# A change to a kernel

A Trainium2 kernel in Tile. Each change is traced through the code before it is run; then its result is given, and at the end why.

## The inputs

From the reference program:

~~~python
D_MODEL = 1024
BATCH = 1
SEQ = 2048
DEPTH = 1
HEAD_DIM = 64
DIL_PAIRS = ((128, 1), (512, 4), (2048, 16))
DIL_HEADS_PER_GROUP = 4
DIL_HEADS = DIL_HEADS_PER_GROUP * len(DIL_PAIRS)
DIL_WIDTH = DIL_HEADS * HEAD_DIM
DIL_OUT_WIDTH = DIL_HEADS_PER_GROUP * HEAD_DIM
SWA_WINDOW = 128
SWA_Q_HEADS = 8
SWA_KV_HEADS = 2
SWA_Q_WIDTH = SWA_Q_HEADS * HEAD_DIM
SWA_KV_WIDTH = SWA_KV_HEADS * HEAD_DIM
ROPE_THETA = 500000.0
ROPE_DIM = HEAD_DIM // 4
D_FF = 4 * D_MODEL
BLOCK = 128
EPS = 1e-6
NEG = -1e30
IN_SIZES = (DIL_WIDTH, DIL_WIDTH, DIL_WIDTH, SWA_Q_WIDTH, SWA_KV_WIDTH, SWA_KV_WIDTH, D_MODEL, D_MODEL)
IN_WIDTH = sum(IN_SIZES)
kernel_name = "hybrid_dilated_swa_sink_gated_block"
_drawn_inputs = setup_inputs
def setup_inputs(seed: int = 0) -> dict:
    key = jax.random.key(seed)
    ks = jax.random.split(key, 16)
    f32 = jnp.float32
    def w(k, shape, fan_in):
        return jax.random.normal(k, shape, f32) * (fan_in ** -0.5)
    def gain(k, shape):
        return 1.0 + 0.02 * jax.random.normal(k, shape, f32)
    x = jax.random.normal(ks[0], (BATCH, SEQ, D_MODEL), f32)
    offset = jax.random.randint(ks[1], (BATCH, 1), 0, 1024, dtype=jnp.int32)
    positions = (offset + jnp.arange(SEQ, dtype=jnp.int32)[None, :]).astype(jnp.int32)
    return {
        "x": x,
        "positions": positions,
        "ln1_g": gain(ks[2], (DEPTH, D_MODEL)),
        "w_in": w(ks[3], (DEPTH, D_MODEL, IN_WIDTH), D_MODEL),
        "q_norm_a": gain(ks[4], (DEPTH, HEAD_DIM)),
        "k_norm_a": gain(ks[5], (DEPTH, HEAD_DIM)),
        "q_norm_b": gain(ks[6], (DEPTH, HEAD_DIM)),
        "k_norm_b": gain(ks[7], (DEPTH, HEAD_DIM)),
        "sinks": 0.5 * jax.random.normal(ks[8], (DEPTH, SWA_Q_HEADS), f32),
        "w_branch_a": w(ks[9], (DEPTH, DIL_OUT_WIDTH, D_MODEL), DIL_OUT_WIDTH),
        "w_branch_b": w(ks[10], (DEPTH, SWA_Q_WIDTH, D_MODEL), SWA_Q_WIDTH),
        "w_out": w(ks[11], (DEPTH, D_MODEL, D_MODEL), D_MODEL),
        "ln2_g": gain(ks[12], (DEPTH, D_MODEL)),
        "w_up": w(ks[13], (DEPTH, D_MODEL, D_FF), D_MODEL),
        "w_down": w(ks[14], (DEPTH, D_FF, D_MODEL), D_FF),
    }
def setup_inputs(seed=0):
    import zlib
    import numpy as np
    out = dict(_drawn_inputs(seed))
    spreads = {}
    factors = {'ln1_g': 8.0,
     'q_norm_a': 8.0,
     'k_norm_a': 8.0,
     'q_norm_b': 8.0,
     'k_norm_b': 8.0,
     'sinks': 200.0,
     'ln2_g': 9.308}
    for name, (base, spread) in spreads.items():
        noise = np.random.default_rng([zlib.crc32(name.encode()), seed]).standard_normal(out[name].shape)
        drawn = base * np.exp(spread * noise) if base else spread * noise
        out[name] = __import__('jax').numpy.asarray(drawn.astype(out[name].dtype))
    for name, factor in factors.items():
        out[name] = (out[name] * factor).astype(out[name].dtype)
    return out
~~~

## The kernel

This version passes the check below. Parts that the changes do not touch are left out, as marked.

~~~python
import math
import numpy as np
import concourse.bass as bass
import concourse.tile as tile
from concourse import mybir
from concourse.masks import make_identity
F32 = mybir.dt.float32
F32R = mybir.dt.float32r
BF16 = mybir.dt.bfloat16
I32 = mybir.dt.int32
AF = mybir.ActivationFunctionType
ALU = mybir.AluOpType
AX = mybir.AxisListType.X
PSUM = bass.MemoryType.PSUM
DRAM = bass.MemoryType.DRAM
P = 128
D = 1024
S = 2048
KD = D // P
NB = S // P
HD = 64
HALF = 8
DFF = 4096
FC = 256
EPS = 1e-6
NEG = -1e30
QA, KA, VA, QB, KB, GA, GB = 0, 768, 1536, 2304, 2816, 3072, 4096
ROPE_THETA = 500000.0
RIGHT = "right"
def _two_pi_terms(total, bits, n):
    out, rest = [], total
    for _ in range(n - 1):
        e = math.floor(math.log2(abs(rest))) - (bits - 1)
        t = math.floor(rest / 2.0 ** e) * 2.0 ** e
        out.append(t)
        rest -= t
    out.append(float(np.float32(rest)))
    return out
def hybrid_layer(tc, x, positions, ln1_g, w_in, q_norm_a, k_norm_a, q_norm_b, k_norm_b, sinks,
# ... lines 40 to 45 left out
    const = tc.alloc_tile_pool(name="const", bufs=1)
    rawp = tc.alloc_tile_pool(name="rawp", bufs=3)
    wap = tc.alloc_tile_pool(name="wap", bufs=16)
    hTp = tc.alloc_tile_pool(name="hTp", bufs=1)
    edge = tc.alloc_tile_pool(name="edge", bufs=1, side=RIGHT)
    edge.tile([P, 56], F32, name="edge_pad")
    att = tc.alloc_tile_pool(name="att", bufs=1, side=RIGHT)
    few = tc.alloc_tile_pool(name="few", bufs=1, side=RIGHT)
    psp = tc.alloc_tile_pool(name="psp", bufs=8, space=PSUM)
    dram = tc.alloc_tile_pool(name="scratch", bufs=1, space=DRAM)
    def raw(name):
        return rawp.tile([P, D], F32, tag="raw", name=name)
    def bank(name):
        return psp.tile([P, 512], F32, tag="ps", name=name)
    def T(name, dtype=F32):
        return att.tile([P, 512], dtype, tag="T", bufs=11, name=name)
    def split(hi, lo, src, eng=None):
        nc.scalar.copy(hi, src)
        (eng or nc.vector).tensor_tensor(lo, src, hi, op=ALU.subtract)
    def mm3(out, lhs, rhs, first, last, more=False):
        nc.tensor.matmul(out, lhs[0], rhs[0], start=first, stop=False, skip_group_check=more)
        nc.tensor.matmul(out, lhs[0], rhs[1], start=False, stop=False, skip_group_check=more)
        nc.tensor.matmul(out, lhs[1], rhs[0], start=False, stop=last, skip_group_check=more)
    ident = const.tile([P, P], F32, name="ident")
    make_identity(nc, ident)
    mhalf = const.tile([P, 10], F32, name="mhalf")
    nc.vector.memset(mhalf, -0.5)
    g1T = const.tile([P, KD], F32, name="g1T")
    g2T = const.tile([P, KD], F32, name="g2T")
    sink_b = few.tile([P, 8], F32, name="sink_b")
    nsink_b = few.tile([P, 8], F32, name="nsink_b")
    gains = att.tile([P, 4, HD], F32, name="gains")
    UW = 264
    hT = hTp.tile([P, KD, S], F32, name="hT")
    hT_dram = dram.tile([P, KD, S], F32, name="hT_dram")
    xin = {}
    def load_x(i):
        xin[i] = raw(f"x{i}")
        nc.sync.dma_start(xin[i], x[i * P:(i + 1) * P, :])
    def rms_scale(src, junk, pool, i, tag):
        ss = pool.tile([P, 1], F32, tag="ss", bufs=2, name=f"ss{tag}{i}")
        nc.scalar.activation(junk, src, AF.Square, scale=1.0 / 32.0, accum_out=ss)
        rs = pool.tile([P, 1], F32, tag="rsx", bufs=2, name=f"rsx{tag}{i}")
        nc.gpsimd.tensor_scalar(ss, ss, EPS, None, op0=ALU.add)
        nc.gpsimd.tensor_tensor(rs, ss, mhalf[:, 0:1], op=ALU.pow)
        return rs
    def hpre(i):
        xt = xin[i]
        junk = att.tile([P, D], BF16, tag="T", bufs=11, name=f"junk{i}")
        rs = rms_scale(xt, junk, few, i, "x")
        nc.vector.tensor_scalar(xt, xt, rs, None, op0=ALU.mult)
    def hpost(i):
        xt = xin.pop(i)
        for half in range(2):
            pt = bank(f"hps{i}_{half}")
            ks = slice(4 * half, 4 * half + 4)
            for j in range(4):
                k = 4 * half + j
                nc.tensor.transpose(pt[:, j * P:(j + 1) * P], xt[:, k * P:(k + 1) * P], ident)
            nc.vector.tensor_tensor(hT[:, ks, i * P:(i + 1) * P], pt.rearrange("p (j t) -> p j t", j=4),
                                    g1T[:, ks].unsqueeze(2).broadcast_to([P, 4, P]), op=ALU.mult)
        nc.sync.dma_start(hT_dram[:, :, i * P:(i + 1) * P], hT[:, :, i * P:(i + 1) * P])
    group_w, group_r = {}, {}
    def wa_tiles(g, k):
        group_w[g, k] = [wap.tile([P, 768], F32R, tag="wa", name=f"wa{e}{g}_{k}") for e in "hl"]
        return group_w[g, k]
    def um_raw(name):
        return few.tile([P, 3, UW], F32, tag="um", bufs=2, name=name).rearrange("p a b -> p (a b)")[:, 0:768]
    def load_group_w(g, k, r=None):
        if r is None:
            r = um_raw(f"rw{g}_{k}") if k in (3, 4) else raw(f"rw{g}_{k}")[:, 0:768]
        group_r[g, k] = r
        if g == 3:
            nc.sync.dma_start(r, w_in[k * P:(k + 1) * P, QB:QB + 768])
        else:
            src = w_in[k * P:(k + 1) * P, 0:3 * 768].rearrange("p (a c) -> p a c", a=3)
            nc.sync.dma_start(r.rearrange("p (a c) -> p a c", a=3), src[:, :, 256 * g:256 * g + 256])
    def split_group_w(g, k):
        hi, lo = wa_tiles(g, k)
        split(hi, lo, group_r.pop((g, k)), nc.gpsimd if k in (1, 4) else nc.vector)
    def load_first_w(k):
        rows = slice(k * P, (k + 1) * P)
        if k in (3, 4, 5, 6):
            load_group_w(0, k, um_raw(f"rw0_{k}") if k > 4 else raw(f"rw0_{k}")[:, 0:768])
            group_r[0, k] = [(group_r[0, k], slice(0, 768))]
            return
        r1, r2 = T(f"rw0a{k}"), T(f"rw0b{k}")[:, 0:256]
        nc.sync.dma_start(r1.rearrange("p (a c) -> p a c", a=2),
                          w_in[rows, 0:2 * 768].rearrange("p (a c) -> p a c", a=2)[:, :, 0:256])
        nc.sync.dma_start(r2, w_in[rows, VA:VA + 256])
        group_r[0, k] = [(r1, slice(0, 512)), (r2, slice(512, 768))]
    def split_first_w(k):
        hi, lo = wa_tiles(0, k)
        for r, cols in group_r.pop((0, k)):
            split(hi[:, cols], lo[:, cols], r, nc.gpsimd if k in (4, 6) else nc.vector)
    masks = att.tile([P, 2, 3, P], F32, name="masks")
    def make_masks():
        nc.gpsimd.memset(masks, 0.0)
        for j, cmp in enumerate((ALU.is_ge, ALU.is_gt)):
            for e in (0, 2):
                nc.gpsimd.affine_select(out=masks[:, j, e, :], in_=masks[:, j, e, :], compare_op=cmp, fill=NEG,
                                        base=0, pattern=[[1, P]], channel_multiplier=-1)
            nc.gpsimd.affine_select(out=masks[:, j, 1, :], in_=masks[:, j, 1, :], compare_op=ALU.is_ge, fill=NEG,
                                    base=0, pattern=[[-1, P]], channel_multiplier=1)
    cs = att.tile([P, 2, 3, NB, HALF], F32, name="cs")
    pos_rows = T("pos_rows", I32)[0:NB, 0:P]
    pos_i = few.tile([P, 2, NB], I32, name="pos_i")
    posf = few.tile([P, 3, NB], F32, name="posf")
    def rope_positions():
        rowf = T("rowf")[0:NB, 0:P]
        nc.vector.tensor_copy(rowf, pos_rows)
        pp = bank("posps")
        nc.tensor.transpose(pp[:, 0:NB], rowf, ident[0:NB, 0:NB])
        nc.vector.tensor_copy(posf[:, 0, :], pp[:, 0:NB])
        nc.vector.tensor_copy(posf[:, 1, :].rearrange("p (r b) -> p b r", b=4),
                              pos_i[:, 0, :].rearrange("p (b r) -> p b r", r=4))
        nc.vector.tensor_copy(posf[:, 2, :], pos_i[:, 1, :])
    def rope_tables(ls):
        inv_freq = np.float32(ROPE_THETA) ** (-np.arange(0, 16, 2, dtype=np.float32) / np.float32(16))
        nl = ls.stop - ls.start
        size = nl * NB * HALF
        flat, nf = T(f"rope{nl}")[:, 0:size], T(f"ropen{nl}")[:, 0:size]
        ang = flat.rearrange("p (n i) -> p n i", i=HALF)
        for i in range(HALF):
            nc.vector.tensor_scalar(ang[:, :, i], posf[:, ls, :].rearrange("p l n -> p (l n)"), float(inv_freq[i]),
                                    None, op0=ALU.mult)
        ni = T(f"ropei{nl}", I32)[:, 0:size]
        for mult in (8192, 1):
            period = 2.0 * math.pi * mult
            nc.vector.tensor_scalar(nf, flat, 1.0 / period, None, op0=ALU.mult)
            nc.vector.tensor_copy(ni, nf)
            nc.vector.tensor_copy(nf, ni)
            for t in _two_pi_terms(period, 7, 5):
                nc.vector.scalar_tensor_tensor(flat, nf, -t, flat, op0=ALU.mult, op1=ALU.add)
        nc.vector.tensor_scalar(flat, flat, 3.1415925, -3.1415925, op0=ALU.min, op1=ALU.max)
        nc.scalar.activation(cs[:, 1, ls].rearrange("p l n i -> p (l n i)"), flat, AF.Sin)
        nc.vector.tensor_scalar(nf, flat, -1.0, None, op0=ALU.mult)
        nc.vector.tensor_tensor(nf, nf, flat, op=ALU.max)
        nc.vector.tensor_scalar(nf, nf, -1.0, math.pi / 2, op0=ALU.mult, op1=ALU.add)
        nc.scalar.activation(cs[:, 0, ls].rearrange("p l n i -> p (l n i)"), nf, AF.Sin)
    blocks = [(g, n) for g in range(4) for n in range(NB)]
    NBL = len(blocks)
    st = [{} for _ in blocks]
    u_dram = [dram.tile([S, UW], F32, name=f"u_dram{g}") for g in range(3)]
    o_dram = dram.tile([P, 6, S], F32, name="o_dram")
    ring = att.tile([P, 3, 12, P], F32R, name="ring")
    def toks(g, n):
        if g == 1:
            return (n // 4) + 4 * P * (n % 4), 4
        if g == 2:
            return n, 16
        return n * P, 1
    def has_prev(t):
        g, n = blocks[t]
        return {0: n > 0, 1: n % 4 > 0, 2: False, 3: n > 0}[g]
    def key_blocks(t):
        if not has_prev(t):
            return [0]
        return [0, 1] if t % 3 == 0 else [1, 0]
    def a_split(t):
        g, n = blocks[t]
        t0, step = toks(g, n)
        src = hT[:, :, bass.ds(t0, P, step=step)]
        hs = st[t]["hs"] = []
        for q in range(2):
            pair = [att.tile([P, 4, P], F32R, tag="hs", bufs=6, name=f"hs{e}{t}_{q}") for e in "hl"]
            split(pair[0], pair[1], src[:, 4 * q:4 * q + 4, :], nc.gpsimd if q or g == 3 else nc.vector)
            hs += [[p[:, k, :] for p in pair] for k in range(4)]
    def a_project(t):
        g, n = blocks[t]
        s = st[t]
        hs = s.pop("hs")
        psA, psB = s["ps"] = bank(f"psA{g}_{n}"), bank(f"psB{g}_{n}")
        for k in range(KD):
            w = group_w[g, k]
            mm3(psA, hs[k], [w_[:, 0:512] for w_ in w], k == 0, k == KD - 1)
            mm3(psB[:, 0:256], hs[k], [w_[:, 512:768] for w_ in w], k == 0, k == KD - 1)
    def a_stats(t):
# ... lines 224 to 228 left out
        ss = few.tile([P, 10], F32, tag="hss", bufs=2, name=f"hss{t}")
        rs = s["rs"] = few.tile([P, 10], F32, tag="hrs", bufs=2, name=f"hrs{t}")
        nv = 128 if g == 3 else 256
        v = s["v"] = att.tile([P, 256], F32, tag="v", bufs=6, name=f"v{t}")
        nc.scalar.activation(sq.rearrange("p h d -> p (h d)"), psA, AF.Square, scale=0.125)
        nc.vector.tensor_reduce(ss[:, 0:8], sq, axis=AX, op=ALU.add)
        if g == 3:
            sqk = few.tile([P, 2, HD], F32, tag="t2", bufs=1, name=f"sqk{t}")
            nc.scalar.activation(sqk.rearrange("p h d -> p (h d)"), psB[:, 0:P], AF.Square, scale=0.125)
            nc.vector.tensor_reduce(ss[:, 8:10], sqk, axis=AX, op=ALU.add)
        nc.gpsimd.tensor_scalar(ss[:, 0:nh], ss[:, 0:nh], EPS, None, op0=ALU.add)
        nc.gpsimd.tensor_tensor(rs[:, 0:nh], ss[:, 0:nh], mhalf[:, 0:nh], op=ALU.pow)
        nc.scalar.copy(v[:, 0:nv], psB[:, 256 - nv:256])
    def a_norm(t):
        g, n = blocks[t]
        s = st[t]
        psA, psB = s.pop("ps")
        rs = s.pop("rs")
        qn = s["qn"] = att.tile([P, 10, HD], F32, tag="qn", bufs=2, name=f"qn{t}")
        if g == 3:
            nc.vector.tensor_tensor(qn[:, 0:8, :].rearrange("p (j e) d -> p e j d", e=2),
                                    psA.rearrange("p (e j d) -> p e j d", e=2, d=HD),
                                    rs[:, 0:8].rearrange("p (e j) -> p e j", e=2).unsqueeze(3)
                                    .broadcast_to([P, 2, 4, HD]), op=ALU.mult)
            nc.vector.tensor_tensor(qn[:, 8:10, :], psB[:, 0:P].rearrange("p (h d) -> p h d", d=HD),
                                    rs[:, 8:10].unsqueeze(2).broadcast_to([P, 2, HD]), op=ALU.mult)
            nh = 10
            for hs, j in ((slice(0, 8), 2), (slice(8, 10), 3)):
                nc.gpsimd.tensor_tensor(qn[:, hs, :], qn[:, hs, :],
                                        gains[:, j:j + 1, :].broadcast_to([P, hs.stop - hs.start, HD]), op=ALU.mult)
        else:
            nh = 8
            nc.vector.tensor_tensor(qn[:, 0:8, :], psA.rearrange("p (h d) -> p h d", d=HD),
                                    rs[:, 0:8].unsqueeze(2).broadcast_to([P, 8, HD]), op=ALU.mult)
            q4 = qn[:, 0:8, :].rearrange("p (a h) d -> p a h d", a=2)
            nc.gpsimd.tensor_tensor(q4, q4, gains[:, 0:2, :].unsqueeze(2).broadcast_to([P, 2, 4, HD]), op=ALU.mult)
        l = g % 3
        t1 = few.tile([P, 10, 16], F32, tag="t1", bufs=1, name=f"t1{t}")
        t2 = few.tile([P, 10, 16], F32, tag="t2", bufs=1, name=f"t2{t}")
        cos = cs[:, 0, l, n:n + 1, :].unsqueeze(2).broadcast_to([P, nh, 2, HALF])
        sin = cs[:, 1, l, n:n + 1, :].unsqueeze(2).broadcast_to([P, nh, 2, HALF])
        rot = qn[:, 0:nh, 0:16].rearrange("p h (e i) -> p h e i", e=2)
        nc.gpsimd.tensor_tensor(t2[:, 0:nh, :].rearrange("p h (e i) -> p h e i", e=2), rot, sin, op=ALU.mult)
        nc.gpsimd.tensor_tensor(t1[:, 0:nh, :].rearrange("p h (e i) -> p h e i", e=2), rot, cos, op=ALU.mult)
        nc.gpsimd.tensor_tensor(qn[:, 0:nh, 0:8], t1[:, 0:nh, 0:8], t2[:, 0:nh, 8:16], op=ALU.subtract)
# ... lines 274 to 291 left out
        for src, ea, eb in parts:
# ... lines 293 to 298 left out
    def c_scores(t):
# ... lines 300 to 312 left out
        mx = few.tile([P, 8], F32, tag="mx", bufs=2, name=f"mx{t}")
        if g == 3:
            nm = few.tile([P, 8], F32, tag="nm", bufs=2, name=f"nm{t}")
            den = few.tile([P, 8], F32, tag="den3", bufs=2, name=f"den{t}")
        else:
            s["u"] = few.tile([P, UW], F32, tag="UT", bufs=4, name=f"ut{t}")
# ... lines 319 to 347 left out
        if g == 3:
            es = few.tile([P, 8], F32, tag="es", bufs=2, name=f"es{t}")
# ... lines 350 to 413 left out
        t0, step = toks(g, n)
# ... lines 415 to 420 left out
    def merge_load(i):
        u = merging[i] = few.tile([P, 3, UW], F32, tag="um", bufs=2, name=f"um{i}")
        for g in range(3):
            nc.sync.dma_start(u[:, g, :], u_dram[g][i * P:(i + 1) * P, :])
    def merge_weigh(i):
        u = merging[i]
        nm, den = u[:, :, 256:260], u[:, :, 260:264]
        mm = few.tile([P, 4], F32, tag="mm", bufs=2, name=f"mm{i}")
        e = few.tile([P, 3, 4], F32, tag="me", bufs=2, name=f"me{i}")
# ... lines 430 to 443 left out
    def merge_out(i):
        u = merging.pop(i)
        pm = bank(f"pm{i}")
        for j in range(2):
            nc.tensor.transpose(pm[:, j * P:(j + 1) * P], u[:, 0, j * P:(j + 1) * P], ident)
        oT = T(f"mT{i}")[:, 0:256]
        nc.scalar.copy(oT, pm[:, 0:256])
        nc.sync.dma_start(o_dram[:, 0:2, i * P:(i + 1) * P], oT.rearrange("p (j t) -> p j t", j=2))
# ... lines 452 to 467 left out
    for j in (0, 2):
        nc.gpsimd.tensor_scalar(gains[:, j, :], gains[:, j, :], 0.125, None, op0=ALU.mult)
    nc.sync.dma_start(sink_b, sinks[0:1, :].broadcast_to([P, 8]))
    nc.gpsimd.tensor_scalar(nsink_b, sink_b, -1.0, None, op0=ALU.mult)
    nc.sync.dma_start(g2T, ln2_g[0].rearrange("(k p) -> p k", p=P), allow_slow_non_contiguous=True)
    for k in range(KD):
# ... lines 474 to 478 left out
    mix_dram = dram.tile([P, KD, S], F32, name="mix_dram")
# ... lines 480 to 484 left out
    def A4(name):
        return pools["A"].tile([P, D], F32R, tag="A", bufs=10, name=name)
    def B4(name, dtype=F32R):
        return pools["B"].tile([P, D], dtype, tag="B", bufs=19, name=name)
    def tmp(name, dtype=F32, shape=(P, 512)):
        return pools["A"].tile(list(shape), dtype, tag="tmp", bufs=4, name=name)
    def wslot(name):
        return pools["w"].tile([P, D], F32R, tag="w", bufs=16, name=name)
    def split_raw(name, r, n=D, eng=None):
        hi, lo = wslot(name + "h"), wslot(name + "l")
        split(hi[:, 0:n], lo[:, 0:n], r[:, 0:n], eng)
        return hi, lo
    def halves(name, src, c0, alloc, eng=None):
        r = raw(name + "r")
        nc.sync.dma_start(r.rearrange("p (k t) -> p k t", k=2), src[:, :, c0:c0 + 512])
        hi, lo = alloc(name + "h"), alloc(name + "l")
        split(hi, lo, r, eng)
        return [(hi[:, e * 512:(e + 1) * 512], lo[:, e * 512:(e + 1) * 512]) for e in range(2)]
    def load_hs(c, k2):
        alloc = A4 if c % 2 == 0 or k2 == 0 else B4
        hs_.setdefault(c, []).extend(halves(f"hs{c}_{k2}", hT_dram[:, 2 * k2:2 * k2 + 2, :], 512 * c, alloc))
    def load_os(c, i2):
        os_.setdefault(c, []).extend(halves(f"os{c}_{i2}", o_dram[:, 2 * i2:2 * i2 + 2, :], 512 * c, B4))
    def gate_weights(hf, m):
        cols = slice(m * P, (m + 1) * P)
        res = gw[hf, m] = []
        for a, c0 in enumerate((GA, GB)):
            r = raw(f"rg{hf}_{m}_{a}")
            nc.sync.dma_start(r.rearrange("p (k n) -> p k n", k=KD), w_src[:, :, c0 + m * P:c0 + (m + 1) * P])
            w = split_raw(f"wg{hf}_{m}_{a}", r, eng=nc.gpsimd if a else nc.vector)
            res.append([[w_[:, k * P:(k + 1) * P] for w_ in w] for k in range(KD)])
        r = raw(f"rb{hf}_{m}")
        rv = r[:, 0:6 * P].rearrange("p (i n) -> p i n", i=6)
        nc.sync.dma_start(rv[:, 0:2, :], wa_src[:, :, cols])
        for e in range(2):
            nc.sync.dma_start(rv[e * HD:(e + 1) * HD, 2:6, :], wb_src[e][:, :, cols])
        w = split_raw(f"wb{hf}_{m}", r, 6 * P, eng=nc.gpsimd)
        res.append([[w_[:, i * P:(i + 1) * P] for w_ in w] for i in range(6)])
    def gate_unit(m, c, a):
        pg = bank(f"pg{m}_{c}_{a}")
        w = gw[c // 2, m][a]
        for k in range(KD):
            mm3(pg, w[k], hs_[c][k], k == 0, k == KD - 1)
        sg = gate[m, c, a] = tmp(f"sig{m}_{c}_{a}")
        nc.scalar.activation(sg, pg, AF.Sigmoid)
    def branch_unit(m, c):
        w = gw[c // 2, m][2]
        for a, js in ((0, (0, 1)), (1, (2, 3, 4, 5))):
            pb = bank(f"pb{m}_{c}_{a}")
            for j in js:
                mm3(pb, w[j], os_[c][j], j == js[0], j == js[-1])
            nc.vector.tensor_tensor(gate[m, c, a], gate[m, c, a], pb, op=ALU.mult)
        nc.vector.tensor_tensor(gate[m, c, 0], gate[m, c, 0], gate[m, c, 1], op=ALU.add)
        nc.sync.dma_start(mix_dram[:, m, 512 * c:512 * c + 512], gate[m, c, 0])
    for t in range(NBL + 5):
        if 0 < t < NBL - 1:
            a_split(t + 1)
        if t < NBL:
            a_project(t)
            g, n = blocks[t]
            if n == NB - 1 and g < 3:
                for k in range(KD):
                    split_group_w(g + 1, k)
# ... lines 548 to 552 left out
            a_stats(t)
            if n == NB - 2 and g < 3:
                for k in range(5):
                    load_group_w(g + 1, k)
        if t == NBL:
            hTp.release()
            wap.release()
            pools["w"] = tc.alloc_tile_pool(name="wp", bufs=16)
            pools["A"] = tc.alloc_tile_pool(name="ga", bufs=1)
            for k2 in range(4):
                load_hs(0, k2)
            gate_weights(0, 0)
        if t + 2 < NB:
            hpost(t + 2)
        if 0 <= t - 1 < NBL and t != NBL:
            b_transpose(t - 1)
        if 0 <= t - 2 < NBL:
# ... lines 570 to 580 left out
        if 0 <= t - 5 < NBL:
            f_outputs(t - 5)
        if t + 3 < NB:
            load_x(t + 3)
            hpre(t + 3)
        m = t - (3 * NB + 5)
        if 0 <= m < NB:
            merge_weigh(m)
            merge_out(m)
        if 0 <= m + 1 < NB:
            merge_load(m + 1)
        if t >= NBL + 1:
# ... lines 593 to 598 left out
    pools["B"] = tc.alloc_tile_pool(name="gb", bufs=1, side=RIGHT)
# ... lines 600 to 611 left out
    gate_weights(0, 2)
    order = [(0, m) for m in range(2, 8)] + [(1, m) for m in range(8)]
    for i, (hf, m) in enumerate(order):
        for c in (2 * hf, 2 * hf + 1):
            for a in range(2):
                gate_unit(m, c, a)
            branch_unit(m, c)
            if c % 2 == 0 and i + 1 < len(order):
                gate_weights(*order[i + 1])
            if hf == 0 and m == 7:
                for k2 in range(4):
                    load_hs(c + 2, k2)
                for i2 in range(3):
                    load_os(c + 2, i2)
    PRODUCTS = (("A11", "B11"), ("S1", "T1"), ("S2", "T2"), ("S4", "B22"), ("S3", "T3"), ("A12", "B21"),
                ("A22", "T4"))
    A_NAMES, B_NAMES = [p[0] for p in PRODUCTS], [p[1] for p in PRODUCTS]
    BANKS = (0, 1, 0, 1, 0, 2, 0)
    HN = 1024
    x2_dram = dram.tile([S, D], F32, name="x2_dram")
    b_dram = [{n: dram.tile([P, 4, 512], F32, name=f"b_dram{hf}_{n}") for n in B_NAMES} for hf in range(2)]
    pools["B"].release()
    pools["A"].release()
    poolT1 = tc.alloc_tile_pool(name="mT1", bufs=1, side=RIGHT, reuse_waits="tile")
    poolS = tc.alloc_tile_pool(name="mS", bufs=1, side=RIGHT, reuse_waits="tile")
    poolO = tc.alloc_tile_pool(name="oO", bufs=1, reuse_waits="tile")
    x2, hn, hb = {}, {}, {}
    def O4(name, tag, bufs, dtype=F32R):
        return poolO.tile([P, D], dtype, tag=tag, bufs=bufs, name=name)
    def norm2_pre(i):
        xt = x2[i]
        junk = O4(f"junky{i}", "junk", 1, BF16)
        rs = rms_scale(xt, junk, poolO, i, "y")
        hn[i] = O4(f"hn{i}", "hn", 2, F32)
        nc.vector.tensor_scalar(hn[i], xt, rs, None, op0=ALU.mult)
    def norm2_post(i):
        hf, c, j = i // 8, i // 4 % 2, i % 4
        xt = hn.pop(i)
        cols = slice(j * P, (j + 1) * P)
        def keep(n, t):
            nc.sync.dma_start(b_dram[hf][n][:, :, cols], t)
        for half in range(2):
            pt = bank(f"h2ps{i}_{half}")
            for q in range(4):
                k = 4 * half + q
                nc.tensor.transpose(pt[:, q * P:(q + 1) * P], xt[:, k * P:(k + 1) * P], ident)
            ks = slice(4 * half, 4 * half + 4)
            t2 = hb[half, c] = poolO.tile([P, 4, P], F32, tag="hb", bufs=6, name=f"hb{i}_{half}")
            nc.vector.tensor_tensor(t2, pt.rearrange("p (j t) -> p j t", j=4),
                                    g2T[:, ks].unsqueeze(2).broadcast_to([P, 4, P]), op=ALU.mult)
        if c == 0:
            keep("B11", hb[0, 0])
            keep("B21", hb[1, 0])
            return
        keep("B22", hb[1, 1])
        def summed(n, a, b):
            t = poolO.tile([P, 4, P], F32, tag="hsum", bufs=3, name=f"hsum{n}_{i}")
            nc.gpsimd.tensor_tensor(t, a, b, op=ALU.subtract)
            keep(n, t)
            return t
        t1 = summed("T1", hb[0, 1], hb[0, 0])
        t2 = summed("T2", hb[1, 1], t1)
        summed("T3", hb[1, 1], hb[0, 1])
        summed("T4", hb[1, 0], t2)
    def load_mix(i):
        r = raw(f"rmix{i}")
        nc.sync.dma_start(r.rearrange("p (k t) -> p k t", k=KD), mix_dram[:, :, i * P:(i + 1) * P])
        mx = O4(f"mh{i}", "mx", 4), O4(f"ml{i}", "mx", 4)
        split(mx[0], mx[1], r)
        x2[i] = O4(f"x2_{i}", "x2", 2, F32)
        nc.sync.dma_start(x2[i], x[i * P:(i + 1) * P, :])
        return mx
    Bops = [{}, {}]
    def token_operand(hf, o):
        n = B_NAMES[o]
        pool = poolT1 if (o < 4 if hf == 0 else 2 <= o < 6) else pools["T2"]
        bufs = 8 if pool is poolT1 else 10
        t = Bops[hf][n] = [pool.tile([P, 4, 512], F32R, tag="t", bufs=bufs, name=f"{n}{e}{hf}") for e in "hl"]
        for q in range(2):
            r = raw(f"rb{hf}_{n}_{q}")
            ks = slice(2 * q, 2 * q + 2)
            rv = r.rearrange("p (k t) -> p k t", k=2)
            nc.sync.dma_start(rv, b_dram[hf][n][:, ks, :])
            split(t[0][:, ks, :], t[1][:, ks, :], rv, nc.gpsimd if q else nc.vector)
    up_src = w_up.rearrange("(h k p) n -> h p k n", p=P, h=2)
    NF = DFF // FC
    def up_operands(hf, f):
        r = []
        for h in range(2):
            r.append(raw(f"rwu{hf}_{f}_{h}").rearrange("p (k n) -> p k n", k=4))
            nc.sync.dma_start(r[h], up_src[h][:, :, f * FC:(f + 1) * FC])
        a11, a21 = r[0][:, :, 0:P], r[0][:, :, P:2 * P]
        a12, a22 = r[1][:, :, 0:P], r[1][:, :, P:2 * P]
        def summed(n, a, b, op, eng):
            t = poolS.tile([P, 4, P], F32, tag="s", bufs=2, name=f"s{n}_{hf}_{f}")
            eng.tensor_tensor(t, a, b, op=op)
            return t
        res = {}
        def put(n, src):
            res[n] = [poolS.tile([P, 4, P], F32R, tag="S", bufs=12, name=f"{n}{e}_{hf}_{f}") for e in "hl"]
            split(res[n][0], res[n][1], src, nc.gpsimd)
        put("A11", a11)
        s1 = summed("1", a21, a22, ALU.add, nc.gpsimd)
        put("S1", s1)
        s2 = summed("2", s1, a11, ALU.subtract, nc.gpsimd)
        put("S2", s2)
        put("S4", summed("4", a12, s2, ALU.subtract, nc.vector))
        put("S3", summed("3", a11, a21, ALU.subtract, nc.vector))
        put("A12", a12)
        put("A22", a22)
        return res
    wo = []
    for k in range(KD):
        r = raw(f"rwo{k}")
        nc.sync.dma_start(r, w_out[k * P:(k + 1) * P, :])
        wo.append(split_raw(f"wo{k}", r, eng=nc.gpsimd if k % 2 else nc.vector))
    order = [8 * hf + 4 * c + j for hf in range(2) for j in range(4) for c in range(2)]
    mx = load_mix(order[0])
    for n, i in enumerate(order):
        nxt = load_mix(order[n + 1]) if n + 1 < NB else None
        for nh in range(2):
            ns = slice(nh * 512, (nh + 1) * 512)
            po = bank(f"po{i}_{nh}")
            for k in range(KD):
                ks = slice(k * P, (k + 1) * P)
                mm3(po, [t[:, ks] for t in mx], [t[:, ns] for t in wo[k]], k == 0, k == KD - 1)
            nc.vector.tensor_tensor(x2[i][:, ns], x2[i][:, ns], po, op=ALU.add)
        nc.sync.dma_start(x2_dram[i * P:(i + 1) * P, :], x2[i])
        if n > 0:
            norm2_post(order[n - 1])
        norm2_pre(i)
        if 10 <= n < 14:
            token_operand(0, n - 10)
        mx = nxt
    A_next = up_operands(0, 0)
    norm2_post(order[-1])
    poolO.release()
    pools["w"].release()
    pools["T2"] = tc.alloc_tile_pool(name="mT2", bufs=1, side=RIGHT, reuse_waits="tile")
    poolU = tc.alloc_tile_pool(name="mU", bufs=1, reuse_waits="tile")
    poolF = tc.alloc_tile_pool(name="mF", bufs=1, reuse_waits="tile")
    u_ops_dram = [[dram.tile([P, 7, 4, 2, P], F32, name=f"u2_dram{hf}_{F}") for F in range(NF // 2)] for hf in range(2)]
    def Ft(name):
        return poolF.tile([P, 512], F32, tag="f", bufs=3, name=name)
    def up_products(hf, f, A, B, then):
        u = poolU.tile([P, 7, 512], F32, tag="u", bufs=2, name=f"u_{hf}_{f}")
        a11, a21, a12, a22 = u[:, 0, :], Ft(f"a21_{hf}_{f}"), u[:, 5, :], u[:, 6, :]
        ps = [bank(f"p{n}{hf}_{f}") for n in "abc"]
        def relu2(t, src=None):
            nc.scalar.activation(t, t if src is None else src, AF.Relu)
            nc.scalar.activation(t, t, AF.Square)
        for i, (a, b) in enumerate(PRODUCTS):
            p, more = ps[BANKS[i]], i not in (0, 1, 5)
            for k in range(4):
                mm3(p, [t[:, k, :] for t in A[a]], [t[:, k, :] for t in B[b]], k == 0 and not more, k == 3, more)
            if i == 0:
                nc.scalar.copy(a11, p)
            elif i == 1:
                nc.scalar.copy(a22, p)
            elif i == 2:
                nc.scalar.copy(a21, p)
            elif i == 3:
                nc.vector.tensor_tensor(a21, a21, p, op=ALU.add)
                relu2(a21)
            elif i == 4:
                nc.vector.tensor_tensor(a22, a22, p, op=ALU.add)
                relu2(a22)
                nc.vector.tensor_tensor(u[:, 1, :], a21, a22, op=ALU.add)
            elif i == 5:
                nc.vector.tensor_tensor(a11, a11, p, op=ALU.add)
                relu2(a11)
                nc.vector.tensor_tensor(u[:, 2, :], u[:, 1, :], a11, op=ALU.subtract)
                nc.vector.tensor_tensor(u[:, 4, :], a11, a21, op=ALU.subtract)
            else:
                relu2(a12, p)
                nc.vector.tensor_tensor(u[:, 3, :], a12, u[:, 2, :], op=ALU.subtract)
            then(i)
        nc.sync.dma_start(u_ops_dram[hf][f // 2][:, :, :, f % 2, :], u.rearrange("p o (j t) -> p o j t", j=4))
    Wops = {}
    def down_operands(F, ns, fs, quarter, temp):
        ts = {}
        for n in B_NAMES:
            for f in fs:
                b = [[quarter(f, m, n_) for n_ in range(2)] for m in range(2)]
                if n[0] == "B":
                    src = b[int(n[1]) - 1][int(n[2]) - 1]
                else:
                    x_, y_ = {"T1": (b[0][1], b[0][0]), "T2": (b[1][1], ts.get(f)), "T3": (b[1][1], b[0][1]),
                              "T4": (b[1][0], ts.get(f))}[n]
                    if n in ("T3", "T4") and n not in ns:
                        continue
                    src = ts[f] if n in ("T2", "T4") else temp(n, f)
                    nc.vector.tensor_tensor(src, x_, y_, op=ALU.subtract)
                    if n == "T1":
                        ts[f] = src
                if n in ns:
                    if (F, n) not in Wops:
                        Wops[F, n] = pools["T2"].tile([P, 2, 2, 512], F32R, tag="t", bufs=10, name=f"w{n}_{F}")
                    t = Wops[F, n]
                    split(t[:, 0, f, :], t[:, 1, f, :], src, nc.gpsimd)
    def down_rows(F, f, m):
        t0 = (2 * F + f) * FC + m * P
        return slice(t0, t0 + P)
    def first_down_operands():
        for f in range(2):
            r = []
            for m in range(2):
                r.append(raw(f"rwd0_{f}_{m}"))
                nc.sync.dma_start(r[m], w_down[down_rows(0, f, m), :])
            down_operands(0, B_NAMES[0:4], [f], lambda f, m, n: r[m][:, n * 512:(n + 1) * 512],
                          lambda n, f: Ft(f"w{n}s0_{f}"))
    def next_down_operands(F, ns):
        b = {}
        for f in range(2):
            for m in range(2):
                for n in range(2):
                    b[f, m, n] = poolS.tile([P, 512], F32, tag="S", bufs=12, name=f"rwd{F}_{f}_{m}_{n}")
                    nc.sync.dma_start(b[f, m, n], w_down[down_rows(F, f, m), n * 512:(n + 1) * 512])
        down_operands(F, ns, range(2), lambda f, m, n: b[f, m, n],
                      lambda n, f: poolS.tile([P, 512], F32, tag="S" if n == "T1" else "s",
                                              bufs=12 if n == "T1" else 2, name=f"w{n}s{F}_{f}"))
    for hf in range(2):
        if hf == 0:
            for o in range(4, 7):
                token_operand(0, o)
        for f in range(NF):
            A = A_next
            last = f == NF - 1
            def then(i):
                if hf == 0 and last and i < 5:
                    token_operand(1, i + 2)
            up_products(hf, f, A, Bops[hf], then)
            if f + 1 < NF or hf == 0:
                A_next = up_operands(hf + last, 0 if last else f + 1)
            if hf == 0 and f in (NF - 4, NF - 3):
                token_operand(1, f - (NF - 4))
            if hf == 1 and f == NF - 5:
                first_down_operands()
    poolF.release()
    poolU.release()
    poolV = tc.alloc_tile_pool(name="mV", bufs=1, reuse_waits="tile")
    acc = []
    for p in range(8):
        a = poolT1.tile([P, 2, D], F32, tag="t", bufs=8, name=f"acc{p}")
        for c in range(2):
            i = 8 * (p // 4) + 4 * c + p % 4
            nc.sync.dma_start(a[:, c, :], x2_dram[i * P:(i + 1) * P, :])
        acc.append(a)
    GOES = ((0, 0), (1, 1), (0, 1), (0, 1), (1, 1), (0, 0), (1, 0))
    LAST = {3: (0, 1), 4: (1, 1), 5: (0, 0), 6: (1, 0)}
    def u_operand(F, g, o):
        hf, j = g // 2, 2 * (g % 2)
        r = raw(f"ru{F}_{g}_{o}")[:, 0:512]
        nc.sync.dma_start(r.rearrange("p (j f t) -> p j f t", j=2, f=2), u_ops_dram[hf][F][:, o, j:j + 2, :, :])
        t = poolV.tile([P, 2, 512], F32R, tag="v", bufs=9, name=f"uo{F}_{g}_{o}")
        split(t[:, 0, :], t[:, 1, :], r, nc.gpsimd)
        return t.rearrange("p h (j f t) -> p h j f t", j=2, f=2)
    NFF = NF // 2
    for F in range(NFF):
        for g in range(4):
            ps = [[bank(f"pd{F}_{g}_{q}_{b}") for b in range(3)] for q in range(2)]
            for i in range(7):
                U = u_operand(F, g, i)
                if F == 0 and g == 0 and i == 0:
                    next_down_operands(0, B_NAMES[4:7])
                w = Wops[F, B_NAMES[i]]
                first = i in (0, 1, 5)
                for q in range(2):
                    p = ps[q][BANKS[i]]
                    for f in range(2):
                        mm3(p, [U[:, e, q, f, :] for e in range(2)], [w[:, e, f, :] for e in range(2)],
                            f == 0 and first, f == 1, not first)
                for q in range(2):
                    p = ps[q][BANKS[i]]
                    c, n = GOES[i]
                    ns = slice(n * 512, (n + 1) * 512)
                    t = acc[2 * g + q][:, c, ns]
                    nc.vector.tensor_tensor(t, t, p, op=ALU.add)
                    if F == NFF - 1 and i in LAST:
                        pr = 2 * g + q
                        b = 8 * (pr // 4) + 4 * c + pr % 4
                        nc.sync.dma_start(out[b * P:(b + 1) * P, ns], t)
            if g == 1 and F + 1 < NFF:
                next_down_operands(F + 1, B_NAMES)
    for pool in (poolV, pools["T2"], poolS, poolT1, edge, dram, psp, rawp, const):
        pool.release()
_INS = ['x', 'positions', 'ln1_g', 'w_in', 'q_norm_a', 'k_norm_a', 'q_norm_b', 'k_norm_b', 'sinks',
        'w_branch_a', 'w_branch_b', 'w_out', 'ln2_g', 'w_up', 'w_down']
def kernel(**inputs):
# ... lines 901 to 904 left out
    for name in _INS:
        a = np.ascontiguousarray(inputs[name])
        arrays[f"in_{name}_dram"] = a
        args.append(nc.dram_tensor(f"in_{name}_dram", a.shape, mybir.dt.from_np(a.dtype), kind="ExternalInput").ap())
    args.append(nc.dram_tensor("out_0_dram", (1, S, D), F32, kind="ExternalOutput").ap())
# ... lines 910 to 914 left out
~~~

## The check

Each version is built for the chip and then run in the instruction-level simulator with its race detector on. The run must end, and the outputs must be finite and agree with the reference within bounds. A version can fail by a data race, a semaphore race, a deadlock, NaN or inf, wrong values, a read of memory that it has not written, or a refusal by the build. The simulator fills memory that was never written with NaN and refuses most reads of bytes that still belong to an earlier tile. Tile gives a tile its slot at its first write; tiles of one tag take their slots in the order in which the code first writes them, while other ready work may be reordered; a deadlock over slots is found when the kernel is built.

## Change 1, to the kernel above

~~~diff
--- before.py
+++ after.py
@@ -70,6 +70,7 @@
     make_identity(nc, ident)
     mhalf = const.tile([P, 10], F32, name="mhalf")
     nc.vector.memset(mhalf, -0.5)
+    late = const.tile([P, 2, 2], F32, name="late")
     g1T = const.tile([P, KD], F32, name="g1T")
     g2T = const.tile([P, KD], F32, name="g2T")
     sink_b = few.tile([P, 8], F32, name="sink_b")
@@ -82,10 +83,11 @@
     def load_x(i):
         xin[i] = raw(f"x{i}")
         nc.sync.dma_start(xin[i], x[i * P:(i + 1) * P, :])
-    def rms_scale(src, junk, pool, i, tag):
-        ss = pool.tile([P, 1], F32, tag="ss", bufs=2, name=f"ss{tag}{i}")
+    def rms_scale(src, junk, pool, i, tag, ss=None, rs=None):
+        if ss is None:
+            ss = pool.tile([P, 1], F32, tag="ss", bufs=2, name=f"ss{tag}{i}")
+            rs = pool.tile([P, 1], F32, tag="rsx", bufs=2, name=f"rsx{tag}{i}")
         nc.scalar.activation(junk, src, AF.Square, scale=1.0 / 32.0, accum_out=ss)
-        rs = pool.tile([P, 1], F32, tag="rsx", bufs=2, name=f"rsx{tag}{i}")
         nc.gpsimd.tensor_scalar(ss, ss, EPS, None, op0=ALU.add)
         nc.gpsimd.tensor_tensor(rs, ss, mhalf[:, 0:1], op=ALU.pow)
         return rs
@@ -644,7 +646,7 @@
         rs = rms_scale(xt, junk, poolO, i, "y")
         hn[i] = O4(f"hn{i}", "hn", 2, F32)
         nc.vector.tensor_scalar(hn[i], xt, rs, None, op0=ALU.mult)
-    def norm2_post(i):
+    def norm2_post(i, tile_hb, tile_sum):
         hf, c, j = i // 8, i // 4 % 2, i % 4
         xt = hn.pop(i)
         cols = slice(j * P, (j + 1) * P)
@@ -656,7 +658,7 @@
                 k = 4 * half + q
                 nc.tensor.transpose(pt[:, q * P:(q + 1) * P], xt[:, k * P:(k + 1) * P], ident)
             ks = slice(4 * half, 4 * half + 4)
-            t2 = hb[half, c] = poolO.tile([P, 4, P], F32, tag="hb", bufs=6, name=f"hb{i}_{half}")
+            t2 = hb[half, c] = tile_hb(i, half)
             nc.vector.tensor_tensor(t2, pt.rearrange("p (j t) -> p j t", j=4),
                                     g2T[:, ks].unsqueeze(2).broadcast_to([P, 4, P]), op=ALU.mult)
         if c == 0:
@@ -665,7 +667,7 @@
             return
         keep("B22", hb[1, 1])
         def summed(n, a, b):
-            t = poolO.tile([P, 4, P], F32, tag="hsum", bufs=3, name=f"hsum{n}_{i}")
+            t = tile_sum(n, i)
             nc.gpsimd.tensor_tensor(t, a, b, op=ALU.subtract)
             keep(n, t)
             return t
@@ -673,6 +675,10 @@
         t2 = summed("T2", hb[1, 1], t1)
         summed("T3", hb[1, 1], hb[0, 1])
         summed("T4", hb[1, 0], t2)
+    def hb_tile(i, half):
+        return poolO.tile([P, 4, P], F32, tag="hb", bufs=6, name=f"hb{i}_{half}")
+    def hsum_tile(n, i):
+        return poolO.tile([P, 4, P], F32, tag="hsum", bufs=3, name=f"hsum{n}_{i}")
     def load_mix(i):
         r = raw(f"rmix{i}")
         nc.sync.dma_start(r.rearrange("p (k t) -> p k t", k=KD), mix_dram[:, :, i * P:(i + 1) * P])
@@ -692,7 +698,7 @@
             ks = slice(2 * q, 2 * q + 2)
             rv = r.rearrange("p (k t) -> p k t", k=2)
             nc.sync.dma_start(rv, b_dram[hf][n][:, ks, :])
-            split(t[0][:, ks, :], t[1][:, ks, :], rv, nc.gpsimd if q else nc.vector)
+            split(t[0][:, ks, :], t[1][:, ks, :], rv, nc.gpsimd if q and (hf, o) > (0, 3) else nc.vector)
     up_src = w_up.rearrange("(h k p) n -> h p k n", p=P, h=2)
     NF = DFF // FC
     def up_operands(hf, f):
@@ -737,14 +743,14 @@
                 mm3(po, [t[:, ks] for t in mx], [t[:, ns] for t in wo[k]], k == 0, k == KD - 1)
             nc.vector.tensor_tensor(x2[i][:, ns], x2[i][:, ns], po, op=ALU.add)
         nc.sync.dma_start(x2_dram[i * P:(i + 1) * P, :], x2[i])
-        if n > 0:
-            norm2_post(order[n - 1])
-        norm2_pre(i)
+        if 0 < n < NB - 1:
+            norm2_post(order[n - 1], hb_tile, hsum_tile)
+        if n < NB - 2:
+            norm2_pre(i)
         if 10 <= n < 14:
             token_operand(0, n - 10)
         mx = nxt
     A_next = up_operands(0, 0)
-    norm2_post(order[-1])
     poolO.release()
     pools["w"].release()
     pools["T2"] = tc.alloc_tile_pool(name="mT2", bufs=1, side=RIGHT, reuse_waits="tile")
@@ -753,6 +759,15 @@
     u_ops_dram = [[dram.tile([P, 7, 4, 2, P], F32, name=f"u2_dram{hf}_{F}") for F in range(NF // 2)] for hf in range(2)]
     def Ft(name):
         return poolF.tile([P, 512], F32, tag="f", bufs=3, name=name)
+    def late_norm2(i):
+        xt = hn[i] = raw(f"x2l{i}")
+        nc.sync.dma_start(xt, x2_dram[i * P:(i + 1) * P, :])
+        junk = raw(f"hbl{i}")
+        st_ = late[:, i // 4 % 2, :]
+        rs = rms_scale(xt, junk, None, i, "z", st_[:, 0:1], st_[:, 1:2])
+        nc.vector.tensor_scalar(xt, xt, rs, None, op0=ALU.mult)
+        norm2_post(i, lambda i, half: junk[:, half * 512:(half + 1) * 512].rearrange("p (k t) -> p k t", k=4),
+                   lambda n, i: Ft(f"hsl{n}{i}").rearrange("p (k t) -> p k t", k=4))
     def up_products(hf, f, A, B, then):
         u = poolU.tile([P, 7, 512], F32, tag="u", bufs=2, name=f"u_{hf}_{f}")
         a11, a21, a12, a22 = u[:, 0, :], Ft(f"a21_{hf}_{f}"), u[:, 5, :], u[:, 6, :]
@@ -830,6 +845,11 @@
         down_operands(F, ns, range(2), lambda f, m, n: b[f, m, n],
                       lambda n, f: poolS.tile([P, 512], F32, tag="S" if n == "T1" else "s",
                                               bufs=12 if n == "T1" else 2, name=f"w{n}s{F}_{f}"))
+    u_raw = {}
+    def u_load(F, g, o):
+        hf, j = g // 2, 2 * (g % 2)
+        r = u_raw[F, g, o] = raw(f"ru{F}_{g}_{o}")[:, 0:512]
+        nc.sync.dma_start(r.rearrange("p (j f t) -> p j f t", j=2, f=2), u_ops_dram[hf][F][:, o, j:j + 2, :, :])
     for hf in range(2):
         if hf == 0:
             for o in range(4, 7):
@@ -840,9 +860,17 @@
             def then(i):
                 if hf == 0 and last and i < 5:
                     token_operand(1, i + 2)
+            if last and hf == 0:
+                A_next = up_operands(1, 0)
+            if last and hf == 1:
+                for o in range(3):
+                    u_load(0, 0, o)
             up_products(hf, f, A, Bops[hf], then)
-            if f + 1 < NF or hf == 0:
-                A_next = up_operands(hf + last, 0 if last else f + 1)
+            if not last:
+                A_next = up_operands(hf, f + 1)
+            if hf == 0 and f == 3:
+                for i in order[-2:]:
+                    late_norm2(i)
             if hf == 0 and f in (NF - 4, NF - 3):
                 token_operand(1, f - (NF - 4))
             if hf == 1 and f == NF - 5:
@@ -851,20 +879,21 @@
     poolU.release()
     poolV = tc.alloc_tile_pool(name="mV", bufs=1, reuse_waits="tile")
     acc = []
-    for p in range(8):
-        a = poolT1.tile([P, 2, D], F32, tag="t", bufs=8, name=f"acc{p}")
-        for c in range(2):
-            i = 8 * (p // 4) + 4 * c + p % 4
-            nc.sync.dma_start(a[:, c, :], x2_dram[i * P:(i + 1) * P, :])
-        acc.append(a)
+    def load_acc(g):
+        for p in (2 * g, 2 * g + 1):
+            a = poolT1.tile([P, 2, D], F32, tag="t", bufs=8, name=f"acc{p}")
+            for c in range(2):
+                i = 8 * (p // 4) + 4 * c + p % 4
+                nc.sync.dma_start(a[:, c, :], x2_dram[i * P:(i + 1) * P, :])
+            acc.append(a)
+    load_acc(0)
     GOES = ((0, 0), (1, 1), (0, 1), (0, 1), (1, 1), (0, 0), (1, 0))
     LAST = {3: (0, 1), 4: (1, 1), 5: (0, 0), 6: (1, 0)}
     def u_operand(F, g, o):
-        hf, j = g // 2, 2 * (g % 2)
-        r = raw(f"ru{F}_{g}_{o}")[:, 0:512]
-        nc.sync.dma_start(r.rearrange("p (j f t) -> p j f t", j=2, f=2), u_ops_dram[hf][F][:, o, j:j + 2, :, :])
+        if (F, g, o) not in u_raw:
+            u_load(F, g, o)
         t = poolV.tile([P, 2, 512], F32R, tag="v", bufs=9, name=f"uo{F}_{g}_{o}")
-        split(t[:, 0, :], t[:, 1, :], r, nc.gpsimd)
+        split(t[:, 0, :], t[:, 1, :], u_raw.pop((F, g, o)), nc.gpsimd)
         return t.rearrange("p h (j f t) -> p h j f t", j=2, f=2)
     NFF = NF // 2
     for F in range(NFF):
@@ -872,6 +901,8 @@
             ps = [[bank(f"pd{F}_{g}_{q}_{b}") for b in range(3)] for q in range(2)]
             for i in range(7):
                 U = u_operand(F, g, i)
+                if F == 0 and i == 3 and g < 3:
+                    load_acc(g + 1)
                 if F == 0 and g == 0 and i == 0:
                     next_down_operands(0, B_NAMES[4:7])
                 w = Wops[F, B_NAMES[i]]
~~~

### Trace

**Step 1. Hunks in order.**
- `late = const.tile([P, 2, 2], F32)`: 16 bytes in `const`.
- `rms_scale` takes optional `ss`, `rs`.
- `norm2_post` takes two allocators; `hb_tile` and `hsum_tile` hold the old tags.
- `token_operand`: the odd `q` of (0,0) to (0,3) is split on `nc.vector`.
- The `w_out` loop drops norm2 for the last two blocks and drops the final `norm2_post(order[-1])`.
- `late_norm2`: two `raw` tiles per block, `ps` banks, and `Ft` tiles for the sums; run at hf 0, f == 3.
- `u_load`/`u_raw`: three early `raw` loads.
- `up_operands(1, 0)` moves ahead of `up_products(0, 15)`.
- `load_acc` is split by g.

**Step 2. `late` and space.** `const` holds ident 512, mhalf 40, g1T 32, g2T 32 and now 16 bytes. With 32-byte rounding the growth is 32 bytes. The `w_out` phase adds up as const 672, rawp 12288, w 65536, poolO 53376, edge 224, T1 65536, S 28672, in all 226304 of 229376 raw bytes. That exceeds the 208 KiB the Trainium skill calls usable, and this phase had 226272 before the change, so the builder's limit here cannot be the 208 KiB figure. The attention total includes tiles in left-out lines and cannot be formed. A fault of 32 bytes stays possible, not shown.

**Step 3. Which blocks are late?** `order` has j outer and c inner within hf, so `order[-2:]` is 11 and 15. `norm2_pre` runs for n = 0..13, and `norm2_post(order[n - 1])` for n = 1..14, which is order[0..13]. No block is lost or doubled. `late[:, i // 4 % 2, :]` gives index 0 for 11 and 1 for 15. The accumulator writes `ss` before `nc.gpsimd.tensor_scalar(ss, ss, EPS, ...)` reads it. All operands are SBUF, legal for GpSimd.

**Step 4. Data for the late blocks.** `x2_dram` rows of 11 and 15 are stored in the `w_out` loop before `late_norm2` reads them. `b_dram[1]` is first read by `token_operand(1, 0)` at f = 12, after f = 3. The values are covered.

**Step 5. Raw slots at f == 3.** `rawp` has `bufs=3`. The printed order is `A_next = up_operands(hf, f + 1)` and then the late calls. First writes of tag `raw` therefore run: rwu0_4_0, rwu0_4_1, x2l11, hbl11, x2l15, hbl15. Question: can hbl15 get a slot? The holders must be followed.

**Step 6. How long does rwu0_4_1 live?** It carries `a12, a22 = r[1][...]`, and its last reader is `put("A22", a22)`. `put` takes two tiles of tag `S`, `bufs=12`. Seven names, A11, S1, S2, S4, S3, A12, A22, make 14 tiles. Even when every tile of A(3) has been released by `up_products(0, 3)`, the first 12 tiles of A(4) fill all slots. The A22 pair needs a slot from A(4) itself, and those tiles are released only by matmuls of `up_products(0, 4)`, beginning with product i = 0. So rwu0_4_1 stays held until a product of (0, 4) has run. For the passing code that is harmless: nothing stands between `up_operands(0, 4)` and `up_products(0, 4)` that needs more than is free.

**Step 7. What must precede product (0, 4) i = 0?** Its output is `bank("pa0_4")`, tag `ps`. Before it in code come the banks of `norm2_post`: h2ps11_0, h2ps11_1, h2ps15_0, h2ps15_1, the same tag through `bank(...)`. First writes within a tag follow code order, so pa0_4 is first written after h2ps15_1. Eight slots do not alter that order.

**Step 8. What must precede h2ps15_0?** `nc.tensor.transpose(..., xt[...], ident)` reads x2l15 after `nc.vector.tensor_scalar(xt, xt, rs, ...)`. `rs` comes from `nc.scalar.activation(junk, src, AF.Square, ..., accum_out=ss)`, whose `junk` is hbl15. That Square is hbl15's first write and needs a raw slot.

**Step 9. Running the slots by hand.** Products of (0, 3) finish; rwu0_4_0 is freed after S3 is formed. x2l11 and hbl11 take the two slots besides rwu0_4_1. Block 11 proceeds: Square, scaling, transposes into h2ps11_0 and _1, then hb[0,0] and hb[1,0] written as views of hbl11. x2l11 is released and x2l15 takes its slot. The slots now hold:
- rwu0_4_1, until A22(4) is split;
- hbl11, until `summed("T1", hb[0, 1], hb[0, 0])` and `summed("T4", hb[1, 0], t2)` of block 15;
- x2l15, until its own transposes.

hbl15 has no slot. hbl11 and x2l15 wait for work that follows Square of block 15. rwu0_4_1 waits for A22(4), that waits for product (0, 4), that waits by `ps` order for h2ps15_1, and that waits for hbl15. The ring closes.

**Step 10. Can a reordering open it?** Moving loads or splits does not help: each link is a data read, a full tag, or the fixed first-write order of tag `ps`. A22(4) cannot use a slot of A(3), since the 12 earlier A(4) tiles come first in tag `S`. Nothing else uses tag `S` here. The `f` tag adds a further order, hslT1..T4 before a21_0_4, without being needed.

**Step 11. The remaining hunks.** For `up_operands(1, 0)` ahead of products (0, 15): its A22 needs product (1, 0) i = 0, which reads only A11(1, 0) and B11 of hf 1, loaded at f = 12. No late raw tile precedes that bank, so no ring. The three `u_load` tiles read `u_ops_dram[0][0]`, written at f = 0 and 1 of hf 0, and the next raw user follows their splits. `load_acc(g + 1)` at i == 3 fills acc before group g + 1 reads it. The vector splits of `token_operand` are legal.

**Step 12. Weighing.** Values, DRAM order and operands hold as printed; 32 bytes of space remain a small doubt. The slot ring at hf 0, f = 3 is met on every schedule: three raw slots for hbl11, x2l15, hbl15 plus the held rwu0_4_1. The forecast is a deadlock over slots, found at the build.

Verdict before the run: it deadlocks (chance of passing: 5 in 100).

### Result

The version deadlocked.

~~~text
DeadlockException: Deadlock detected!
Tile A22h_0_4_15999 (needed by I-16001, InstTensorCopy from kernel.py::63) is waiting for a slot of tag 'S' of pool 'mS' (bufs=12); all of that tag's slots are held by A11h_0_4_15967, A11l_0_4_15968, A12h_0_4_15995, A12l_0_4_15996, S1h_0_4_15973, S1l_0_4_15974, S2h_0_4_15979, S2l_0_4_15980, S3h_0_4_15991, S3l_0_4_15992, S4h_0_4_15985, S4l_0_4_15986.
Tile hbl15_16026 (needed by I-16027, InstActivation from kernel.py::90) is waiting for a slot of tag 'raw' of pool 'rawp' (bufs=3); all of that tag's slots are held by hbl11_16005, rwu0_4_1_15965, x2l15_16024.
If the tiles on a line above must be live at the same time, raise bufs= for their tag or give some of them another tag.
  line 941, in kernel: with tile.TileContext(nc, schedule_with_timeline_sim=True) as tc:
~~~

## Trying a fix

Step 9 found this ring: `rwu0_4_1` waits through `A22h_0_4` on the 12 full `S` slots, while `hbl11` and `x2l15` complete the `raw` holders and `hbl15` waits. Running the late blocks before `up_operands(0, 4)` removes the held slot.

~~~diff
--- before.py
+++ after.py
@@ -867,9 +867,9 @@
                     u_load(0, 0, o)
             up_products(hf, f, A, Bops[hf], then)
-            if not last:
-                A_next = up_operands(hf, f + 1)
             if hf == 0 and f == 3:
                 for i in order[-2:]:
                     late_norm2(i)
+            if not last:
+                A_next = up_operands(hf, f + 1)
             if hf == 0 and f in (NF - 4, NF - 3):
                 token_operand(1, f - (NF - 4))
~~~

`rwu0_3_1` is freed once product 0 of `up_products(0, 3)` lets A22 split. Then `x2l11`, `hbl11` and `x2l15` fit, and `hbl15` takes the slot of `x2l11` after its transposes. The later `raw` tiles follow. No space is added. The hidden risks are the early `up_operands(1, 0)`, `u_load` and the split `load_acc`; their slot orders recount cleanly, so a pass is likely. Chance of passing: 88 in 100.

The patched version passed the check.

The pass confirms that running the late blocks before `up_operands(0, 4)` cures the fault while keeping the whole change; the patched version was not run on a chip. The `raw` loads for f = 4 now take their slots after those of blocks 11 and 15. `up_operands(1, 0)`, `u_load` and `load_acc` passed with it, but no run tested them alone.

## Why change 1 failed

A slot must not be held across inserted work when that work cannot finish without the slot and the event that frees the slot waits for that work. The rule that closes the case, first writes of one tag in code order, is stated with the check. Before the change the last `norm2_post` also stood after an `up_operands` call and took banks, but its other tiles came from `poolO`, so no second tag closed a ring.

On a chip. The build stops while the instructions are being ordered, so no program exists and nothing reaches a chip.

The trace in hindsight. The trace forecast the deadlock rightly, and steps 6 to 9 decided it. Step 7 rests on the first-write order of `ps`, which the message neither prints nor contradicts.

Step 2's doubt is settled, since the patched version keeps `late` as it was and passes. Step 11's reading of `up_operands(1, 0)` and `load_acc` is borne out with the rest of the patched version. It leaves out that `token_operand` takes `raw` tiles between that call and product (1, 0); each tile is freed by its own split, so one free slot is enough. No deciding step rested on left-out lines.

To carry over. When work that takes slots of a shared tag is inserted between preparing operands and using them, check whether a preparing step still holds such a slot until the later use, whether the inserted work needs that slot to finish, and whether the later use must wait for the inserted work, through data or, as here, through the first-write order of a second shared tag.
